# A change to a kernel

A Trainium2 kernel in raw Bass for eight cores. Each change is traced through the code before it is run; then its result is given, and at the end why.

## The inputs

From the reference program:

~~~python
D_MODEL = 1024
BATCH = 8
SEQ = 2048
DEPTH = 1
DEC_BATCH = 128
DEC_SEQ = 4
HG_HEADS = 4
HG_DK = 128
HG_DV = 128
HG_WIDTH = HG_HEADS * HG_DK
GDN_HEADS = 4
GDN_DK = 128
GDN_DV = 128
GDN_QK = GDN_HEADS * GDN_DK
GDN_V = GDN_HEADS * GDN_DV
CONV_W = 4
CONV_CH = 2 * GDN_QK + GDN_V
MEM_LEN = 256
MEM_HEADS = 4
MEM_HD = 128
MEM_WIDTH = MEM_HEADS * MEM_HD
N_BRANCH = 3
FF_RAW = -(-8 * D_MODEL // 3)
FFN_HIDDEN = -(-FF_RAW // 256) * 256
IN_WIDTH = 4 * HG_WIDTH + CONV_CH + GDN_V + 2 * GDN_HEADS + MEM_WIDTH + N_BRANCH * D_MODEL
CHUNK = 64
EPS = 1e-6
F32 = jnp.float32
def setup_inputs(seed: int = 0) -> dict:
    key = jax.random.key(seed)
    ks = iter(jax.random.split(key, 32))
    def nrm(shape, scale):
        return jax.random.normal(next(ks), shape, F32) * scale
    def gain(shape):
        return 1.0 + nrm(shape, 0.05)
    a_log = jnp.log(jax.random.uniform(next(ks), (DEPTH, GDN_HEADS), F32, 1.0, 16.0))
    dtv = jnp.exp(jax.random.uniform(next(ks), (DEPTH, GDN_HEADS), F32,
                                     math.log(1e-3), math.log(1e-1)))
    dt_bias = dtv + jnp.log(-jnp.expm1(-dtv))
    return {
        "x_prompt": nrm((BATCH, SEQ, D_MODEL), 1.0),
        "x_sample": nrm((DEC_BATCH, DEC_SEQ, D_MODEL), 1.0),
        "mem_prompt": nrm((BATCH, MEM_LEN, D_MODEL), 1.0),
        "cache_mem_k": nrm((DEPTH, DEC_BATCH, MEM_LEN, MEM_HEADS, MEM_HD), 1.0),
        "cache_mem_v": nrm((DEPTH, DEC_BATCH, MEM_LEN, MEM_HEADS, MEM_HD), 1.0),
        "state_hgrn": nrm((DEPTH, DEC_BATCH, HG_HEADS, HG_DK, HG_DV), 0.5),
        "state_gdn": nrm((DEPTH, DEC_BATCH, GDN_HEADS, GDN_DK, GDN_DV), 0.1),
        "state_gdn_conv": nrm((DEPTH, DEC_BATCH, CONV_W - 1, CONV_CH), 1.0),
        "hg_lb_logits": nrm((DEPTH + 1, HG_WIDTH), 0.5),
        "g_pre_mix": gain((DEPTH, D_MODEL)),
        "w_in": nrm((DEPTH, D_MODEL, IN_WIDTH), D_MODEL ** -0.5),
        "w_conv": nrm((DEPTH, CONV_W, CONV_CH), 0.5),
        "a_log": a_log,
        "dt_bias": dt_bias,
        "g_hg_out": gain((DEPTH, HG_WIDTH)),
        "g_gdn_out": gain((DEPTH, GDN_DV)),
        "g_mem": gain((DEPTH, D_MODEL)),
        "w_mem_kv": nrm((DEPTH, D_MODEL, 2 * MEM_WIDTH), D_MODEL ** -0.5),
        "w_br_hg": nrm((DEPTH, HG_WIDTH, D_MODEL), HG_WIDTH ** -0.5),
        "w_br_gdn": nrm((DEPTH, GDN_V, D_MODEL), GDN_V ** -0.5),
        "w_br_mem": nrm((DEPTH, MEM_WIDTH, D_MODEL), MEM_WIDTH ** -0.5),
        "w_out": nrm((DEPTH, D_MODEL, D_MODEL), D_MODEL ** -0.5),
        "g_post_mix": gain((DEPTH, D_MODEL)),
        "g_pre_ffn": gain((DEPTH, D_MODEL)),
        "w_ffn_in": nrm((DEPTH, D_MODEL, 2 * FFN_HIDDEN), D_MODEL ** -0.5),
        "w_ffn_out": nrm((DEPTH, FFN_HIDDEN, D_MODEL), FFN_HIDDEN ** -0.5),
        "g_post_ffn": gain((DEPTH, D_MODEL)),
    }
~~~

## The kernel

This version passes the check below. Parts that the changes do not touch are left out, as marked.

~~~python
import numpy as np
import ml_dtypes
import concourse.bass as bass
import concourse.mybir as mybir
from concourse.ap import AP
from concourse.bass_utils import run_bass_kernel_spmd
F32 = mybir.dt.float32
BF16 = mybir.dt.bfloat16
AF = mybir.ActivationFunctionType
ALU = mybir.AluOpType
NCORES = 8
D = 1024
# ... lines 13 to 16 left out
MEM = 256
FFH = 2816
INW = 7688
EPS = 1e-6
LN_HALF = float(np.log(0.5))
# ... lines 22 to 24 left out
def make_consts():
    c = {}
    s = np.arange(128)[:, None]
    t = np.arange(128)[None, :]
    s6 = np.arange(64)[:, None]
    t6 = np.arange(64)[None, :]
    same = s6 // 4 == t6 // 4
    def half(a):
        z = np.zeros((128, a.shape[1]), np.float32)
        z[:64] = a
        return z
    c["ident"] = np.eye(128)
# ... lines 37 to 50 stand in the diff
    c["scan_s"] = np.broadcast_to(np.arange(256)[None, :] % 4 != 0, (128, 256))
    c["cmneg"] = np.broadcast_to(-1.0 * (t6 // 4 == np.arange(16)[:, None]).reshape(1, 1024), (128, 1024))
    c["bm"] = s // 4 == np.arange(16)[None, :]
    u = np.arange(128)[None, :]
    t = np.arange(128)[:, None]
    for k in range(7):
        m = ((t >> (k + 1)) == (u >> (k + 1))) & ((t >> k) != (u >> k)) & (t > u)
        c["lm%d" % k] = m + np.eye(128)
    c["lm7"] = c["lm0"].T
# ... lines 60 to 64 left out
    arr = np.concatenate([np.asarray(a, np.float32) for a in c.values()], axis=1)
# ... lines 66 to 85 left out
def bc_mid(t_ap, n):
    return AP(t_ap.tensor, t_ap.offset, [list(t_ap.ap[0]), [0, n], list(t_ap.ap[1])])
# ... lines 88 to 103 left out
    def up(self, signal):
        stage = signal.split("_")[0] + "_" + self.name
        self.total[stage] = self.total.get(stage, 0) + 1
        if self.dry:
            sem, at = self.counts.setdefault(signal, (stage, []))
            assert sem == stage, signal
            at.append(self.total[stage])
        return self.sems[stage]
    def wait_ge(self, signal, val):
        if self.dry or val <= 0:
            return
        sem = signal
        if signal in self.counts:
            sem, at = self.counts[signal]
            val = at[val - 1]
        else:
            assert signal in self.sems or "ld" in signal or "st" in signal, signal
        if val > self.seen.get(sem, 0):
            self.h.wait_ge(self.sems[sem], val)
            self.seen[sem] = val
# ... lines 124 to 144 left out
def emit_program(counts, dry):
    nc = bass.Bass("TRN2", target_bir_lowering=False)
    S = Sems(nc)
# ... lines 148 to 184 left out
    PS = [nc.alloc_psum_tensor("psb%d" % i, [128, 512], F32) for i in range(8)]
    PSB = [p.bitcast(BF16) for p in PS]
# ... lines 187 to 189 left out
    sb = Mem(nc, SB_BASE)
# ... lines 191 to 195 left out
    def C(name, n=128, m=None):
        o, w = CONST_OFFS[name]
        return cst[0:n, o:o + (w if m is None else m)]
    ident = C("ident")
# ... lines 200 to 207 left out
    def setup_dve(e):
        h = e.h
        e.wait_ge("ld_vec", 16)
        h.tensor_tensor(out=vc("tmp4", 0, 4), in0=vc("l1", 0, 4), in1=vc("l0", 0, 4),
                        op=ALU.subtract).then_inc(e.up("su_l"), 1)
# ... lines 213 to 215 left out
        h.tensor_scalar(out=vc("tmp4", 0, 4), in0=vc("tmp4", 0, 4), scalar1=1.0, scalar2=None,
                        op0=ALU.add).then_inc(e.up("su_l"), 1)
# ... lines 218 to 220 left out
        h.tensor_scalar(out=vc("oml", 0, 4), in0=vc("lb", 0, 4), scalar1=-1.0, scalar2=1.0,
                        op0=ALU.mult, op1=ALU.add).then_inc(e.up("su_l"), 1)
# ... lines 223 to 231 left out
    def setup_act(e):
        e.wait_ge("su_l", 1)
        e.h.activation(out=vc("tmp4", 0, 4), in_=vc("tmp4", 0, 4), func=AF.Exp).then_inc(e.up("su_exp"), 1)
        e.wait_ge("ld_rows", 16)
        e.h.activation(out=rows[:, 8:16], in_=rows[:, 8:16], func=AF.Exp).then_inc(e.up("su_rows"), 1)
# ... lines 237 to 245 left out
    def norm_act(e, pre, bufs, tiles):
# ... lines 247 to 249 left out
        for r in range(n + 1):
            if r >= 1:
# ... lines 252 to 254 left out
                e.h.activation(out=stat[0:rows, 32 + t:33 + t], in_=stat[0:rows, t:t + 1], func=AF.Ln,
                               scale=1.0 / D, bias=EPS).then_inc(e.up(pre + "ln"), 1)
                e.wait_ge(pre + "ln", t + 1)
                e.h.activation(out=stat[0:rows, 64 + t:65 + t], in_=stat[0:rows, 32 + t:33 + t], func=AF.Exp,
                               scale=-0.5).then_inc(e.up(pre + "ex"), 1)
                e.wait_ge(pre + "ex", t + 1)
                e.wait_ge(pre + "tr", t - 2)
                e.h.activation(out=xs[t % 3][0:rows, :], in_=xb[t % 3][0:rows, :], func=AF.Copy,
                               scale=stat[0:rows, 64 + t:65 + t]).then_inc(e.up(pre + "xs"), 1)
# ... lines 264 to 268 left out
    def norm_pe(e, pre, bufs, tiles):
        e.wait_ge("ld_cst", 16)
        for t, (_, rows, _) in enumerate(tiles):
            e.wait_ge(pre + "xs", t + 1)
            e.wait_ge(pre + "out", t - 2)
            for k in range(8):
                ins = e.h.transpose(out=PSB[t % 3][:, k * 128:k * 128 + rows],
                                    in_=bufs[1][t % 3][0:rows, k * 128:(k + 1) * 128],
                                    identity=C("ident", rows, rows))
# ... lines 278 to 287 left out
    sb = Mem(nc, OFF_W)
# ... lines 289 to 297 left out
    glnv = sb("glnv", [128, 4, 128], F32)
# ... lines 299 to 303 left out
    qT = sb("qT", [128, 4, 128], BF16)
    knT = sb("knT", [128, 4, 128], BF16)
    vT = sb("vT", [128, 4, 128], BF16)
    sqk = sb("sqk", [128, 4, 128], BF16)
# ... lines 308 to 327 stand in the diff
    vbt_2 = [sb("vbt%d" % i, [128, 4, 128], BF16) for i in two]
    Tn = [sb("Tn%d" % i, [128, 4, 128], BF16) for i in two]
    PTb = [sb("PT%d" % i, [128, 4, 128], BF16) for i in two]
    Vb = sb("Vb", [128, 4, 128], BF16)
# ... lines 332 to 338 left out
    ogs_2 = [sb("ogs%d" % i, [128, 512], BF16) for i in two]
    hv_2 = [sb("hv%d" % i, [128, 512], BF16) for i in two]
# ... lines 341 to 343 left out
    eG_2 = [sb("heG%d" % i, [128, 4, 128], F32) for i in two]
    qt_2 = [sb("hqt%d" % i, [128, 4, 128], BF16) for i in two]
    kt_2 = [sb("hkt%d" % i, [128, 4, 128], BF16) for i in two]
    thg_2 = [sb("hthg%d" % i, [128, 512], F32) for i in two]
# ... lines 348 to 370 left out
    def h4(t, W, n=128):
        return t[0:n, :].rearrange("p (h t) -> p h t", h=4)[:, :, 0:W]
    def width(n):
        return 64 if n == 16 else 128
    def mk(name, n, m=None):
        return C(name + ("_s" if n == 16 else "_p"), width(n), m)
    HLAG = 1
    def of(pair, n):
        return pair[2 if n == 16 else n % 2]
    USES = []
    BANK = {}
    FREED = {
        "crt0": lambda n: ("a_crh", 1), "crt1": lambda n: ("a_crh", 2),
# ... lines 384 to 392 stand in the diff
    }
    def use(e, name, n):
        i = len(USES)
        if i >= 3:
            prev, m = USES[i - 3]
            e.wait_ge(*FREED[prev](m))
        USES.append((name, n))
        BANK[name, n] = i % 3
        return PS[i % 3]
    def bank(name, n):
        return PS[BANK[name, n]]
# ... lines 404 to 406 left out
        src, W = x_rows(n)
# ... lines 408 to 410 left out
        W = width(n)
# ... lines 412 to 416 left out
    def x_rs_act(e, n):
        W = width(n)
# ... lines 419 to 422 left out
        e.h.activation(out=xst[0:W, 34 + n:35 + n], in_=xst[0:W, 17 + n:18 + n], func=AF.Exp,
                       scale=-0.5).then_inc(e.up("x_rs"), 1)
    def x_xs_pool(e, n):
        W = width(n)
# ... lines 427 to 429 left out
    def x_tr_pe(e, n):
        W = width(n)
        use(e, "x", n)
        e.wait_ge("x_xs", n + 1)
        for k in range(8):
            ins = e.h.transpose(out=PSB[BANK["x", n]][:, k * 128:k * 128 + W], in_=xs[n % 2][0:W, k * 128:(k + 1) * 128],
                                identity=C("ident", W, W))
        ins.then_inc(e.up("x_tr"), 1)
    def x_out_dve(e, n):
        W = width(n)
# ... lines 440 to 446 left out
        W = width(n)
# ... lines 448 to 486 left out
        h.tensor_tensor(out=dgw[:, :, :], in0=AP(cst, CONST_OFFS["ident"][0], [[NCONST, 128], [0, 48], [1, 128]]),
                        in1=AP(vec, VC["w_conv"], [[NVEC, 128], [1, 48], [0, 128]]), op=ALU.mult)
# ... lines 489 to 496 left out
        W = width(n)
# ... lines 498 to 502 left out
    def g_exp_act(e, n):
        W = width(n)
        e.wait_ge("a_n8", n + 1)
        e.h.activation(out=l8[0:W, :], in_=n8[0:W, :], func=AF.Exp, scale=-1.0).then_inc(e.up("a_e8"), 1)
        e.wait_ge("a_e8", n + 1)
        e.h.activation(out=l8[0:W, :], in_=l8[0:W, :], func=AF.Ln, bias=1.0).then_inc(e.up("a_l8"), 1)
    def g_x8_dve(e, n):
        h = e.h
        W = width(n)
        e.wait_ge("a_pab", n + 1)
        b = bank("ab", n)
        e.wait_ge("a_gs", n)
        h.tensor_tensor(out=x8[0:W, 0:4], in0=b[0:W, 0:4], in1=rows[0:W, 0:4], op=ALU.add)
        h.tensor_scalar(out=x8[0:W, 4:8], in0=b[0:W, 4:8], scalar1=-1.0, scalar2=None, op0=ALU.mult).then_inc(e.up("a_xb"), 1)
        e.wait_ge("a_xb", n + 1)
        h.scalar_tensor_tensor(out=n8[0:W, :], in0=x8[0:W, :], scalar=-1.0, in1=x8[0:W, :], op0=ALU.mult,
                               op1=ALU.max).then_inc(e.up("a_n8"), 1)
    def g_gs_pool(e, n):
        h = e.h
        W = width(n)
        e.wait_ge("a_l8", n + 1)
        h.tensor_scalar(out=n8[0:W, :], in0=x8[0:W, :], scalar1=0.0, scalar2=None, op0=ALU.max).then_inc(e.up("a_g0"), 1)
        e.wait_ge("a_g0", n + 1)
        h.tensor_tensor(out=n8[0:W, :], in0=n8[0:W, :], in1=l8[0:W, :], op=ALU.add).then_inc(e.up("a_g1"), 1)
        e.wait_ge("a_g1", n + 1)
# ... lines 528 to 534 stand in the diff
        e.wait_ge("a_g4", n + 1)
        h.tensor_copy(out=gs[0:W, 1, :], in_=n8[0:W, :]).then_inc(e.up("a_g5"), 1)
        e.wait_ge("a_g5", n + 1)
        h.tensor_tensor(out=n8[0:W, :], in0=n8[0:W, :], in1=gs[0:W, 1, :], op=ALU.subtract).then_inc(e.up("a_g6"), 1)
        e.wait_ge("a_g6", n + 1)
        h.tensor_copy(out=gs[0:W, 2, :], in_=n8[0:W, :]).then_inc(e.up("a_gs"), 1)
    def project(e, n, g):
        h = e.h
        W = width(n)
        if n == 16 and g == 0:
            e.wait_ge("ld_crow", 16)
            for half in range(2):
                use(e, "crt%d" % half, n)
                pb = PSB[BANK["crt%d" % half, n]]
                for cc in range(6):
                    c = 6 * half + cc
                    ins = h.transpose(out=pb[:, cc * 48:(cc + 1) * 48], in_=crow[0:48, c * 128:(c + 1) * 128],
                                      identity=C("ident", 48, 48))
# ... lines 553 to 555 left out
        b = use(e, "c%d" % g, n)
# ... lines 557 to 562 left out
    def place_act(e, n, g):
# ... lines 564 to 571 left out
        if n == 16:
            h.activation(out=cx[:, 4 * g:4 * g + 4, :, 3:7],
                         in_=h4(b, 64).rearrange("p c (i t) -> p c i t", i=NS), func=AF.Copy).then_inc(e.up("a_cx"), 1)
        else:
            if n == 15:
                h.activation(out=ccv[:, 4 * g:4 * g + 4, :], in_=h4(b, 128)[:, :, 125:128],
                             func=AF.Copy).then_inc(e.up("a_ccv"), 1)
            h.activation(out=cext[:, 4 * g:4 * g + 4, 3:131], in_=h4(b, 128), func=AF.Copy).then_inc(e.up("a_cx"), 1)
    def history_dve(e):
        e.wait_ge("a_conv", 48)
        e.wait_ge("a_chd", 16)
        for half in range(2):
            e.wait_ge("a_crt", half + 1)
            src = PSB[BANK["crt%d" % half, 16]][:, 0:288].rearrange("p (c i j) -> p c i j", c=6, i=NS)
            e.h.tensor_copy(out=cx[:, 6 * half:6 * half + 6, :, 0:3], in_=src).then_inc(e.up("a_crh"), 1)
    def a_pe(e, n):
        h = e.h
        W = width(n)
        smp = n == 16
        xc = xc_3[n % 3]
        def proj4(name, col0):
            b = use(e, name, n)
            for cc in range(4):
                for k in range(8):
                    ins = h.matmul(b[:, cc * 128:cc * 128 + W], lhsT=wgd[:, k, col0 + cc * 128:col0 + (cc + 1) * 128],
                                   rhs=xc[:, k, 0:W], start=(k == 0), stop=(k == 7))
# ... lines 598 to 614 stand in the diff
            for cc in range(4):
                c = 4 * g + cc
                for j in range(4):
                    rhs = cx[:, c, :, j:j + 4] if smp else cext[:, c, j:j + W]
                    ins = h.matmul(b[:, cc * 128:cc * 128 + W], lhsT=dgw[:, j * 12 + c, :], rhs=rhs,
                                   start=(j == 0), stop=(j == 3))
            ins.then_inc(e.up("a_conv"), 1)
        if smp:
            for cb in range(3):
                b = use(e, "cv%d" % cb, n)
# ... lines 625 to 629 left out
        yield
        b = use(e, "gt", n)
        e.wait_ge("a_gs", n + 1)
        for part in range(3):
            h.matmul(b[0:W, 0:4], lhsT=mk("tri", n), rhs=gs[0:W, part, 0:4], start=(part == 0), stop=False)
# ... lines 635 to 641 stand in the diff
        b = use(e, "eb", n)
        for hd in range(4):
            for part in range(3):
                ins = h.matmul(b[:, hd * 128:hd * 128 + W], lhsT=row(part, hd, 128), rhs=mk("tri", n),
# ... lines 646 to 652 stand in the diff
        yield
        conv(2)
        yield
        yield
# ... lines 657 to 663 stand in the diff
        for hd in range(4):
            ins = h.transpose(out=PSB[BANK["vt", n]][0:W, hd * 128:(hd + 1) * 128], in_=vT[:, hd, 0:W], identity=ident)
        ins.then_inc(e.up("a_vt"), 1)
        if n < 16:
            g_ab_pe(e, n + 1)
        proj4("z", 1536).then_inc(e.up("a_pz"), 1)
        yield
        b = use(e, "ss", n)
        e.wait_ge("a_sqk", n + 1)
        for hd in range(4):
# ... lines 674 to 677 left out
        b = use(e, "kk", n)
        e.wait_ge("a_kn", n + 1)
        for hd in range(4):
# ... lines 681 to 687 left out
        for hd in range(4):
# ... lines 689 to 691 left out
        for hd in range(4):
# ... lines 693 to 698 left out
    def a_act(e, n):
        h = e.h
        W = width(n)
        smp = n == 16
        def silu(g):
            e.wait_ge("a_conv", 3 * n + g + 1)
            h.activation(out=th[:, 4 * g:4 * g + 4, 0:W], in_=h4(bank("v%d" % g, n), W), func=AF.Tanh,
                         scale=0.5).then_inc(e.up("a_th"), 1)
        if smp:
            for cb in range(3):
                e.wait_ge("a_pcv", cb + 1)
                h.activation(out=cvo[:, cb * 512:(cb + 1) * 512], in_=bank("cv%d" % cb, n)[0:64, :],
                             func=AF.Copy).then_inc(e.up("a_cvo"), 1)
        place_act(e, n, 2)
        yield
# ... lines 714 to 720 stand in the diff
        e.wait_ge("a_eb", n + 1)
# ... lines 722 to 730 stand in the diff
        if n + 2 <= 16:
            x_sq_act(e, n + 2)
        yield
        silu(2)
# ... lines 735 to 743 stand in the diff
        h.activation(out=of(zsg_2, n)[:, :, 0:W], in_=h4(bank("z", n), W), func=AF.Tanh, scale=0.5).then_inc(e.up("a_zt"), 1)
        yield
        e.wait_ge("a_ss", n + 1)
        h.activation(out=glnv[:, :, 0:W], in_=h4(bank("ss", n), W), func=AF.Ln, bias=4.0 * EPS).then_inc(e.up("a_lnr"), 1)
        e.wait_ge("a_lnr", n + 1)
        h.activation(out=glnv[:, :, 0:W], in_=glnv[:, :, 0:W], func=AF.Exp, scale=-0.5).then_inc(e.up("a_ln"), 1)
        yield
        if n < 16:
            g_exp_act(e, n + 1)
        if n + 2 <= 16:
            x_rs_act(e, n + 2)
# ... lines 755 to 763 left out
    def a_pool(e, n):
        h = e.h
        W = width(n)
# ... lines 767 to 774 left out
        h.tensor_tensor(out=of(sqq_2, n)[:, 0:4 * W].rearrange("p (h t) -> p h t", h=4), in0=qT[:, :, 0:W],
# ... lines 776 to 779 left out
            g_gs_pool(e, n + 1)
        yield
        yield
        yield
    def a_dve(e, n):
# ... lines 785 to 791 stand in the diff
            if g == 0:
                e.wait_ge("a_sqq", n)
            h.scalar_tensor_tensor(out=dst[g][:, :, 0:W], in0=th[:, 4 * g:4 * g + 4, 0:W], scalar=1.0,
                                   in1=h4(bank("v%d" % g, n), W), op0=ALU.add, op1=ALU.mult).then_inc(e.up("a_cst"), 1)
        yield
# ... lines 797 to 807 stand in the diff
        yield
        silu(2)
        if n < 15:
            e.wait_ge("a_conv", 3 * n + 3)
            h.tensor_copy(out=cext[:, :, 0:3], in_=cext[:, :, 128:131]).then_inc(e.up("a_chd"), 1)
# ... lines 813 to 820 left out
        h.tensor_tensor(out=of(vbt_2, n)[0:W, :, :], in0=PSB[BANK["vt", n]][0:W, 0:512].rearrange("p (h d) -> p h d", h=4),
# ... lines 822 to 825 left out
        h.scalar_tensor_tensor(out=zsg[:, :, 0:W], in0=zsg[:, :, 0:W], scalar=1.0, in1=h4(bank("z", n), W),
                               op0=ALU.add, op1=ALU.mult).then_inc(e.up("a_zst"), 1)
        yield
        e.wait_ge("a_ln", n + 1)
        h.tensor_tensor(out=knT[:, :, 0:W], in0=cact[:, :, 0:W], in1=glnv[:, :, 0:W], op=ALU.mult).then_inc(e.up("a_kn"), 1)
# ... lines 831 to 841 stand in the diff
        yield
        e.wait_ge("a_kt", n + 1)
        e.wait_ge("a_eg8", n + 1)
        pb = PSB[BANK["kt", n]]
        kv = pb[0:W, 0:512].rearrange("p (h d) -> p h d", h=4)
        h.tensor_tensor(out=kbg_2[n % 2][0:W, :, :], in0=kv, in1=bc_free(eg8[0:W, 0:4], 128), op=ALU.mult)
        h.tensor_tensor(out=of(khat_2, n)[0:W, :, :], in0=kv, in1=bc_free(eg8[0:W, 4:8], 128),
# ... lines 849 to 851 left out
        h.tensor_tensor(out=of(Aqk_2, n)[0:W, :, 0:W], in0=h4(bank("qk", n), W, W), in1=D1[0:W, :, 0:W],
                        op=ALU.mult).then_inc(e.up("a_A"), 1)
        yield
    def b_pe(e, n):
        h = e.h
# ... lines 857 to 875 stand in the diff
                ins = h.matmul(PS[3 + k % 2][0:T, hd * 128:hd * 128 + T], lhsT=NT[0:T, hd, 0:T], rhs=Tn[cur][0:T, hd, 0:T])
            ins.then_inc(e.up("b_v"), 1)
            yield
            e.wait_ge("b_V", 6 * n + k)
            if k == 1:
                e.wait_ge("b_P0", n + 1)
            else:
                e.wait_ge("b_Pc", 6 * n + k - 1)
            if k < K - 1:
                for hd in range(4):
                    ins = h.matmul(PS[4 - k % 2][0:T, hd * 128:hd * 128 + T], lhsT=PTb[cur][0:T, hd, 0:T], rhs=Vb[0:T, hd, 0:T])
                ins.then_inc(e.up("b_lt"), 1)
            for hd in range(4):
                ins = h.matmul(PS[3 + k % 2][0:T, hd * 128:hd * 128 + T], lhsT=Vb[0:T, hd, 0:T], rhs=PTb[cur][0:T, hd, 0:T])
# ... lines 890 to 892 left out
        PT = PT_s if smp else PTb[cur]
        e.wait_ge("b_Pc", 6 * n + K - 1)
        e.wait_ge("b_onl", n)
        for hd in range(4):
# ... lines 897 to 903 left out
        for hd in range(4):
# ... lines 905 to 911 left out
        for hd in range(4):
            ins = h.matmul(PS[7][:, hd * 128:(hd + 1) * 128], lhsT=of(khat_2, n)[0:T, hd, :], rhs=vnew[0:T, hd, :])
        ins.then_inc(e.up("b_s"), 1)
        e.wait_ge("k_nl", n - HLAG + 1)
        for hd in range(4):
            h.matmul(PS[5][:, hd * T:(hd + 1) * T], lhsT=vnew[0:T, hd, :], rhs=of(Aqk_2, n)[0:T, hd, 0:T],
                     start=True, stop=False)
            ins = h.matmul(PS[5][:, hd * T:(hd + 1) * T], lhsT=gSbf[:, hd, :], rhs=of(qh_2, n)[:, hd, 0:T],
# ... lines 920 to 925 left out
        h.matmul(PS[7][:, 0:4 * T], lhsT=ones, rhs=sq2[:, 0:4 * T], start=True, stop=False)
        h.matmul(PS[7][:, 0:4 * T], lhsT=ones, rhs=of(sqq_2, n)[:, 0:4 * T], start=False, stop=True).then_inc(e.up("b_om"), 1)
        yield
    def b_act(e, n):
        h = e.h
        T = width(n)
# ... lines 932 to 937 stand in the diff
            yield
            nxt = 1 - cur
            if k < K - 1:
                e.wait_ge("b_lt", 5 * n + k)
                h.activation(out=Tn[nxt][0:T, :, 0:T], in_=h4(PS[4 - k % 2], T, T), func=AF.Copy).then_inc(e.up("b_Tc"), 1)
            e.wait_ge("b_lp", 6 * n + k)
            h.activation(out=(PT_s if smp else PTb[nxt])[0:T, :, 0:T], in_=h4(PS[3 + k % 2], T, T), func=AF.Copy).then_inc(e.up("b_Pc"), 1)
# ... lines 945 to 947 left out
        h.activation(out=(nwT_s if smp else nwT)[:, :, 0:T], in_=h4(PS[7], T), func=AF.Copy,
                     scale=-1.0).then_inc(e.up("b_nw"), 1)
# ... lines 950 to 953 left out
        h.activation(out=vnew[0:T, :, :], in_=h4(PS[7], 128, T), func=AF.Copy).then_inc(e.up("b_vn"), 1)
        yield
        e.wait_ge("b_o", n + 1)
        m = 4 * T
        e.wait_ge("b_S32", 4 * n + 4)
        h.activation(out=gSbf[:, :, :], in_=gS32[:, :, :], func=AF.Copy).then_inc(e.up("b_Sbf"), 1)
        h.activation(out=sq2[:, 0:m], in_=PS[5][:, 0:m], func=AF.Square, scale=1.0 / OSC).then_inc(e.up("b_os"), 1)
# ... lines 961 to 963 left out
        h.activation(out=lnv2[:, 0:m], in_=PS[7][:, 0:m], func=AF.Ln, scale=OSC * OSC / 128,
                     bias=512.0 * EPS * EPS).then_inc(e.up("b_onl"), 1)
        e.wait_ge("b_onl", n + 1)
        h.activation(out=lnv2[:, 0:m], in_=lnv2[:, 0:m], func=AF.Exp, scale=-0.5).then_inc(e.up("b_one"), 1)
        yield
    def b_dve(e, n):
        h = e.h
# ... lines 971 to 985 stand in the diff
            h.tensor_tensor(out=Vb[0:T, :, 0:T], in0=h4(PS[3 + k % 2], T, T), in1=lm(k), op=ALU.mult).then_inc(e.up("b_V"), 1)
            yield
            yield
        yield
# ... lines 990 to 994 left out
        for hd in range(4):
            h.scalar_tensor_tensor(out=gS32[:, hd, :], in0=gS32[:, hd, :], scalar=egl_2[n % 2][:, hd:hd + 1],
                                   in1=PS[7][:, hd * 128:(hd + 1) * 128], op0=ALU.mult,
                                   op1=ALU.add).then_inc(e.up("b_S32"), 1)
        yield
        m = 4 * T
# ... lines 1001 to 1006 left out
        h.scalar_tensor_tensor(out=ogs_2[n % 2][:, 0:m].rearrange("p (h t) -> p h t", h=4),
                               in0=gt1[:, 0:m].rearrange("p (h t) -> p h t", h=4), scalar=vc("gghalf"),
                               in1=of(zsg_2, n)[:, :, 0:T], op0=ALU.mult, op1=ALU.mult).then_inc(e.up("b_og"), 1)
# ... lines 1010 to 1015 left out
        W = width(n)
# ... lines 1017 to 1046 left out
    def p_act(e, n):
        h = e.h
        W = width(n)
# ... lines 1050 to 1054 left out
        h.activation(out=of(hv_2, n)[0:W, :], in_=bank("hv", n)[0:W, :], func=AF.Copy).then_inc(e.up("p_v"), 1)
# ... lines 1056 to 1059 left out
        h.activation(out=of(thg_2, n)[:, 0:m].rearrange("p (h t) -> p h t", h=4), in_=h4(bank("hg", n), W), func=AF.Tanh,
                     scale=0.5).then_inc(e.up("p_thg"), 1)
# ... lines 1062 to 1065 left out
        h.activation(out=thf[:, 0:m].rearrange("p (h t) -> p h t", h=4), in_=h4(bank("hf", n), W), func=AF.Tanh,
                     scale=0.5).then_inc(e.up("p_thf"), 1)
# ... lines 1068 to 1070 left out
        h.activation(out=thf[:, 0:m], in_=hkk[:, 0:m], func=AF.Ln, scale=-1.0, bias=1.0).then_inc(e.up("p_lf"), 1)
# ... lines 1072 to 1074 left out
        h.activation(out=of(eG_2, n)[:, :, 0:W], in_=hG[:, 0:m].rearrange("p (h t) -> p h t", h=4),
                     func=AF.Exp).then_inc(e.up("p_eG"), 1)
        h.activation(out=thf[:, 0:m], in_=hG[:, 0:m], func=AF.Exp, scale=-1.0).then_inc(e.up("p_eN"), 1)
        yield
    def p_dve(e, n):
        h = e.h
        W = width(n)
# ... lines 1082 to 1086 left out
        h.scalar_tensor_tensor(out=thg[:, 0:m].rearrange("p (h t) -> p h t", h=4),
                               in0=thg[:, 0:m].rearrange("p (h t) -> p h t", h=4), scalar=1.0,
                               in1=h4(bank("hg", n), W), op0=ALU.add, op1=ALU.mult).then_inc(e.up("p_sg"), 1)
# ... lines 1090 to 1094 left out
        for hd in range(4):
# ... lines 1096 to 1103 left out
        h.tensor_tensor_scan(out=hG[:, 0:m], data0=sc, data1=thf[:, 0:m], initial=0.0, op0=ALU.mult,
                             op1=ALU.add).then_inc(e.up("p_G"), 1)
# ... lines 1106 to 1113 left out
        W = width(n)
# ... lines 1115 to 1119 left out
        for hd in range(4):
# ... lines 1121 to 1130 left out
    def k_pe(e, n):
        h = e.h
        T = width(n)
# ... lines 1134 to 1140 left out
        for hd in range(4):
# ... lines 1142 to 1145 left out
        for hd in range(4):
# ... lines 1147 to 1153 left out
        for hd in range(4):
# ... lines 1155 to 1178 left out
        h.matmul(PS[5][:, 0:4 * T], lhsT=ones, rhs=hsq[:, 0:4 * T]).then_inc(e.up("k_om"), 1)
        yield
    def k_act(e, n):
        h = e.h
        T = width(n)
# ... lines 1184 to 1188 left out
        h.activation(out=(ktok_s if smp else ktok)[0:T, :, :], in_=PSB[BANK["hk", n]][0:T, 0:512].rearrange("p (h d) -> p h d", h=4),
                     func=AF.Copy).then_inc(e.up("k_ktok"), 1)
# ... lines 1191 to 1194 left out
        for b in range(2):
            e.wait_ge("k_S2", 2 * n + b + 1)
            h.activation(out=hSbf[:, :, :], in_=hS32[:, :, :], func=AF.Copy).then_inc(e.up("k_Sb"), 1)
# ... lines 1198 to 1207 left out
        h.activation(out=hlnv[:, 0:m], in_=PS[5][:, 0:m], func=AF.Ln, scale=1.0 / 128, bias=EPS).then_inc(e.up("k_nl"), 1)
        e.wait_ge("k_nl", n + 1)
        h.activation(out=hlnv[:, 0:m], in_=hlnv[:, 0:m], func=AF.Exp, scale=-0.5).then_inc(e.up("k_one"), 1)
        yield
    def k_dve(e, n):
        h = e.h
        T = width(n)
# ... lines 1215 to 1223 left out
        for b in range(2):
# ... lines 1225 to 1227 left out
            h.tensor_tensor(out=hS32[:, :, :], in0=hS32[:, :, :], in1=h4(PS[5], 128), op=ALU.add).then_inc(e.up("k_S1"), 1)
# ... lines 1229 to 1291 left out
    sb = Mem(nc, OFF_MRG)
# ... lines 1293 to 1296 left out
    sb = Mem(nc, 131552)
    m_bufs = ([sb("mxt%d" % i, [128, D], F32) for i in range(2)], mxs, mxs, mnst)
    OFF_STREAM = 143840
    sb = Mem(nc, OFF_STREAM)
# ... lines 1301 to 1347 left out
    SC = 128.0 ** -0.5
# ... lines 1349 to 1415 left out
        for hd in range(4):
# ... lines 1417 to 1428 left out
    def kv_act(e):
# ... lines 1430 to 1435 left out
        for hd in range(4):
            e.wait_ge("m_pk", hd + 1)
            h.activation(out=KT[:, hd, :], in_=PS[hd % 2][:, 0:MEM], func=AF.Copy).then_inc(e.up("m_kt"), 1)
        for mt in range(2):
            for kv in range(2):
                e.wait_ge("m_pkv", 2 * mt + kv + 1)
                h.activation(out=kvo[:, kv, mt, :], in_=PS[2 + kv][:, :], func=AF.Copy).then_inc(e.up("m_kvo"), 1)
    def kv_dve(e):
# ... lines 1444 to 1452 left out
        h.tensor_copy(out=bmf[:, :], in_=C("bm")).then_inc(e.up("m_z"), 1)
# ... lines 1454 to 1502 left out
        W = gw(g)[1]
# ... lines 1504 to 1537 left out
    def merge_out_act(e, i):
        t0, W = gw(i // 8)
        e.wait_ge("g_ad", 2 * i + 2)
        e.h.activation(out=mrgT[:, i % 8, t0:t0 + W], in_=acc[i % 2][:, 0:W], func=AF.Copy, scale=0.5).then_inc(e.up("g_mo"), 1)
    def merge_act(e, g):
        h = e.h
        W = gw(g)[1]
        for fc in range(8):
            i = 8 * g + fc
            for b in range(3):
# ... lines 1548 to 1551 left out
                h.activation(out=thb[par][:, 0:W], in_=PS[par][:, 0:W], func=AF.Tanh, scale=0.5).then_inc(e.up("g_th"), 1)
# ... lines 1553 to 1557 left out
    def merge_dve(e, g):
        h = e.h
        W = gw(g)[1]
        for fc in range(8):
            i = 8 * g + fc
            for b in range(3):
# ... lines 1564 to 1574 left out
                h.scalar_tensor_tensor(out=dst[:, 0:W], in0=thb[par][:, 0:W], scalar=1.0, in1=PS[2 + par][:, 0:W],
                                       op0=ALU.add, op1=ALU.mult).then_inc(e.up("g_st"), 1)
                yield
    def merge_pool(e, g):
        h = e.h
        W = gw(g)[1]
        for fc in range(8):
            i = 8 * g + fc
            yield
            for b in (1, 2):
# ... lines 1585 to 1587 left out
                h.tensor_tensor(out=acc[i % 2][:, 0:W], in0=acc[i % 2][:, 0:W], in1=term[t % 2][:, 0:W],
                                op=ALU.add).then_inc(e.up("g_ad"), 1)
# ... lines 1590 to 1631 left out
    def mem_act(e, g):
        h = e.h
        for heads in mem_steps(g):
            for hd, j, r in heads:
                if r == 0:
                    e.wait_ge("m_q", j + 1)
                    e.wait_ge("m_s", j - 1)
                    h.activation(out=mqT[j % 2][:, :], in_=mb("q", j)[:, 0:256], func=AF.Copy,
                                 scale=-SC).then_inc(e.up("m_qT"), 1)
# ... lines 1641 to 1648 left out
                if r == 5:
                    e.wait_ge("m_tr", j + 1)
                    e.wait_ge("m_o", j - 1)
                    h.activation(out=ET[j % 2][:, :, :].rearrange("p c t -> p (c t)"), in_=mbb("t", j)[:, 0:512],
                                 func=AF.Copy).then_inc(e.up("m_ET"), 1)
# ... lines 1654 to 1697 left out
    def hst_act(e, u):
        h = e.h
        for r in range(10):
            if r < 2:
                e.wait_ge("ld_hs", 16 * (u + 1))
                e.wait_ge("bs_o", u)
                for ii in (2 * r, 2 * r + 1):
                    h.activation(out=S0bf[:, ii, :, :], in_=hS0[:, ii, :, :], func=AF.Copy).then_inc(e.up("ks_c"), 1)
            elif r < 4:
# ... lines 1707 to 1712 left out
                for ii in (2 * r - 4, 2 * r - 3):
                    i = 4 * u + ii
                    h.activation(out=hvm[0:64, ii, :], in_=hv_2[2][0:64, :], func=AF.Copy,
                                 scale=bmf[0:64, i:i + 1]).then_inc(e.up("ks_vm"), 1)
            elif r == 4:
                e.wait_ge("ks_o", u + 1)
                h.activation(out=oSh[:, :, 16 * u:16 * u + 16], in_=mb("ho", u)[:, 0:64].rearrange("p (h t) -> p h t", h=4),
                             func=AF.Copy).then_inc(e.up("ks_oc"), 1)
            yield
    def hst_dve(e, u):
        h = e.h
        for r in range(10):
            if 5 <= r < 9:
# ... lines 1726 to 1728 left out
                h.tensor_tensor(out=hS0[:, r - 5, :, :], in0=hS0[:, r - 5, :, :], in1=h4(mb("hs", i), 128),
                                op=ALU.add).then_inc(e.up("ks_a"), 1)
# ... lines 1731 to 1783 left out
    def gst_act(e, u):
# ... lines 1785 to 1787 left out
        for r in range(13):
# ... lines 1789 to 1798 left out
            elif 5 <= r < 7:
                e.wait_ge("bs_tr", u + 1)
                e.wait_ge("bs_S", 4 * u)
                for ii in (2 * r - 10, 2 * r - 9):
                    i = 4 * u + ii
                    h.activation(out=gvnm[0:64, ii, :], in_=mbb("gt", u)[0:64, 0:512], func=AF.Copy,
                                 scale=bmf[0:64, i:i + 1]).then_inc(e.up("bs_vm"), 1)
# ... lines 1806 to 1819 left out
                h.tensor_tensor(out=gS0[:, r - 9, :, :], in0=gS0[:, r - 9, :, :], in1=h4(mb("gs", i), 128),
                                op=ALU.add).then_inc(e.up("bs_add"), 1)
# ... lines 1822 to 1838 left out
        for hd in range(4):
# ... lines 1840 to 2024 left out
    sb = Mem(nc, OFF_STREAM)
# ... lines 2026 to 2082 left out
    def out_act(e):
# ... lines 2084 to 2086 left out
        for r in range(18):
            if r < 17:
# ... lines 2089 to 2096 left out
                h.activation(out=ostat[0:rows, 40 + r:41 + r], in_=ostat[0:rows, 40 + r:41 + r], func=AF.Ln,
                             scale=1.0 / D, bias=EPS).then_inc(e.up("o_r1"), 1)
                e.wait_ge("o_r1", r + 1)
                h.activation(out=ostat[0:rows, 40 + r:41 + r], in_=ostat[0:rows, 40 + r:41 + r], func=AF.Exp,
                             scale=-0.5).then_inc(e.up("o_rs"), 1)
            if r >= 1:
# ... lines 2103 to 2108 left out
                h.activation(out=ostat[0:rows, 80 + t:81 + t], in_=ostat[0:rows, 60 + t:61 + t], func=AF.Ln,
                             scale=1.0 / D, bias=EPS).then_inc(e.up("o_r2"), 1)
                e.wait_ge("o_r2", t + 1)
                h.activation(out=ostat[0:rows, 80 + t:81 + t], in_=ostat[0:rows, 80 + t:81 + t], func=AF.Exp,
                             scale=-0.5).then_inc(e.up("o_rt"), 1)
                e.wait_ge("o_rt", t + 1)
                e.wait_ge("o_tr", t - 1)
                h.activation(out=ohs[t % 2][0:rows, :], in_=hall[0:rows, t, :], func=AF.Copy,
                             scale=ostat[0:rows, 80 + t:81 + t]).then_inc(e.up("o_hs"), 1)
# ... lines 2118 to 2142 left out
    sb = Mem(nc, OFF_H)
# ... lines 2144 to 2151 left out
    sb = Mem(nc, SB_BASE)
# ... lines 2153 to 2353 left out
def kernel(**inputs):
# ... lines 2355 to 2392 left out
    R = res.results
    yp = np.stack([R[c]["y_prompt"] for c in range(NCORES)], 0)
    ys = np.concatenate([R[c]["y_sample"].reshape(NS, TS, D) for c in range(NCORES)], 0)
    mk = np.stack([R[c]["new_mem_k"].reshape(MEM, 4, 128) for c in range(NCORES)], 0)[None]
# ... lines 2397 to 2404 left out
~~~

## The check

Each version is built for the chip and then run in the instruction-level simulator with its race detector on. The run must end, and the outputs must be finite and agree with the reference within bounds. A version can fail by a data race, a semaphore race, a deadlock, NaN or inf, wrong values, a read of memory that it has not written, or a refusal by the build. The simulator fills memory that was never written with NaN and refuses most reads of bytes that still belong to an earlier tile.

## Change 1, to the kernel above

~~~diff
--- before.py
+++ after.py
@@ -37,14 +37,12 @@
     c["ones"] = np.ones((128, 128))
     c["tri_p"] = s <= t
     c["gt_p"] = s > t
-    c["ntri_p"] = -1.0 * (s <= t)
-    c["neg_p"] = np.where(s <= t, 0.0, -30000.0)
-    c["negs_p"] = np.where(s < t, 0.0, -30000.0)
+    c["capq_p"] = np.where(s <= t, 0.0, -30000.0)
+    c["capn_p"] = np.where(s > t, 0.0, 30000.0)
     c["tri_s"] = half((s6 <= t6) & same)
     c["gt_s"] = half((s6 > t6) & same)
-    c["ntri_s"] = half(-1.0 * ((s6 <= t6) & same))
-    c["neg_s"] = half(np.where((s6 <= t6) & same, 0.0, -30000.0))
-    c["negs_s"] = half(np.where((s6 < t6) & same, 0.0, -30000.0))
+    c["capq_s"] = half(np.where((s6 <= t6) & same, 0.0, -30000.0))
+    c["capn_s"] = half(np.where((s6 > t6) & same, 0.0, 30000.0))
     c["maskH_p"] = (s <= t) & (s // 64 == t // 64)
     c["maskH_s"] = half((s6 <= t6) & same)
     c["scan_p"] = np.broadcast_to(np.arange(512)[None, :] % 64 != 0, (128, 512))
@@ -308,20 +306,21 @@
     eGbc = sb("eGbc", [128, 4, 128], F32)
     D1 = sb("D1", [128, 4, 128], F32)
     T1 = sb("T1", [128, 4, 128], BF16)
-    NTr = sb("NTr", [128, 4, 128], BF16)
+    NT = sb("NT", [128, 4, 128], BF16)
     x8 = sb("x8", [128, 8], F32)
     n8 = sb("n8", [128, 8], F32)
     l8 = sb("l8", [128, 8], F32)
     r8 = sb("r8", [128, 8], F32)
     gs = sb("gs", [128, 3, 8], BF16)
     eg8 = sb("eg8", [128, 8], F32)
+    gcol = sb("gcol", [128, 12], F32)
     hb = sb("hb", [128, 4], F32)
     two = range(2)
     sqq_2 = [sb("sqq%d" % i, [128, 512], BF16) for i in two]
     egl_2 = [sb("egl%d" % i, [128, 4], F32) for i in two]
     qh_2 = [sb("qh%d" % i, [128, 4, 128], BF16) for i in two]
     zsg_2 = [sb("zsg%d" % i, [128, 4, 128], F32) for i in two]
-    NT_2 = [sb("NT%d" % i, [128, 4, 128], BF16) for i in two]
+    NN_2 = [sb("NN%d" % i, [128, 4, 128], BF16) for i in two]
     Aqk_2 = [sb("Aqk%d" % i, [128, 4, 128], BF16) for i in two]
     kbg_2 = [sb("kbg%d" % i, [128, 4, 128], BF16) for i in two]
     khat_2 = [sb("khat%d" % i, [128, 4, 128], BF16) for i in two]
@@ -384,9 +383,8 @@
         "c0": lambda n: ("a_cx", 3 * n + 1), "c1": lambda n: ("a_cx", 3 * n + 2), "c2": lambda n: ("a_cx", 3 * n + 3),
         "cv0": lambda n: ("a_cvo", 1), "cv1": lambda n: ("a_cvo", 2), "cv2": lambda n: ("a_cvo", 3),
         "v0": lambda n: ("a_cst", 3 * n + 1), "v1": lambda n: ("a_cst", 3 * n + 2), "v2": lambda n: ("a_cst", 3 * n + 3),
-        "z": lambda n: ("a_zst", n + 1), "ab": lambda n: ("a_xb", n + 1), "gt": lambda n: ("a_eg8", n + 1),
-        "ss": lambda n: ("a_lnr", n + 1), "eb": lambda n: ("a_eGbc", n + 1), "dd": lambda n: ("a_D", n + 1),
-        "t1": lambda n: ("a_T1", n + 1), "kk": lambda n: ("a_NTr", n + 1), "qk": lambda n: ("a_A", n + 1),
+        "z": lambda n: ("a_zst", n + 1), "ab": lambda n: ("a_xb", n + 1), "gt": lambda n: ("a_gc", n + 1),
+        "ss": lambda n: ("a_lnr", n + 1), "eb": lambda n: ("a_xN", n + 1), "kk": lambda n: ("a_Nr", n + 1), "qk": lambda n: ("a_A", n + 1),
         "kt": lambda n: ("a_kbt", n + 1), "vt": lambda n: ("a_vbt", n + 1), "x": lambda n: ("x_out", n + 1),
         "hv": lambda n: ("p_v", n + 1), "hf": lambda n: ("p_thf", n + 1), "hg": lambda n: ("p_sg", n + 1),
         "hq": lambda n: ("p_qt", n + 1), "hk": lambda n: ("k_ktok", n + 1),
@@ -528,7 +526,7 @@
         e.wait_ge("a_hb", n)
         h.tensor_tensor(out=r8[0:W, :], in0=n8[0:W, :], in1=rows[0:W, 8:16], op=ALU.mult).then_inc(e.up("a_g2"), 1)
         e.wait_ge("a_g2", n + 1)
-        e.wait_ge("a_pt1", n)
+        e.wait_ge("a_eb", n)
         h.tensor_copy(out=gs[0:W, 0, :], in_=r8[0:W, :]).then_inc(e.up("a_g3"), 1)
         e.wait_ge("a_g3", n + 1)
         h.tensor_tensor(out=n8[0:W, :], in0=r8[0:W, :], in1=gs[0:W, 0, :], op=ALU.subtract).then_inc(e.up("a_g4"), 1)
@@ -598,17 +596,6 @@
             return ins
         def row(part, col, m):
             return AP(gs, part * 8 + col, [[24, W], [0, m]])
-        def decays(name, neg):
-            b = use(e, name, n)
-            for hd in range(4):
-                o = b[0:W, hd * 128:hd * 128 + W]
-                for part in range(3):
-                    h.matmul(o, lhsT=row(part, hd, W), rhs=mk("tri", n), start=(part == 0), stop=False)
-                    h.matmul(o, lhsT=mk("ntri", n), rhs=row(part, hd, W), start=False, stop=False)
-                    if name == "t1":
-                        h.matmul(o, lhsT=row(part, 4 + hd, W), rhs=C("ident", W, W), start=False, stop=False)
-                ins = h.matmul(o, lhsT=C("ident", W, W), rhs=mk(neg, n), start=False, stop=True)
-            ins.then_inc(e.up("a_p" + name), 1)
         def conv(g):
             b = use(e, "v%d" % g, n)
             e.wait_ge("a_cx", 3 * n + g + 1)
@@ -635,7 +622,9 @@
         for part in range(3):
             h.matmul(b[0:W, 0:4], lhsT=C("ident", W, W), rhs=gs[0:W, part, 4:8], start=False, stop=(part == 2))
         for part in range(3):
-            ins = h.matmul(b[0:W, 4:8], lhsT=mk("gt", n), rhs=gs[0:W, part, 0:4], start=(part == 0), stop=(part == 2))
+            h.matmul(b[0:W, 4:8], lhsT=mk("gt", n), rhs=gs[0:W, part, 0:4], start=(part == 0), stop=(part == 2))
+        for part in range(3):
+            ins = h.matmul(b[0:W, 8:12], lhsT=mk("tri", n), rhs=gs[0:W, part, 0:4], start=(part == 0), stop=(part == 2))
         ins.then_inc(e.up("a_gt"), 1)
         conv(0)
         yield
@@ -646,7 +635,6 @@
                                start=(part == 0), stop=(part == 2))
         ins.then_inc(e.up("a_eb"), 1)
         yield
-        decays("dd", "neg")
         yield
         conv(1)
         yield
@@ -657,7 +645,6 @@
         if n < 16:
             x_tr_pe(e, n + 1)
         yield
-        decays("t1", "negs")
         yield
         use(e, "vt", n)
         e.wait_ge("a_cst", 3 * n + 3)
@@ -714,7 +701,10 @@
         e.wait_ge("a_gt", n + 1)
         e.wait_ge("a_kbt", n)
         e.wait_ge("a_vbt", n)
-        h.activation(out=eg8[0:W, :], in_=bank("gt", n)[0:W, 0:8], func=AF.Exp).then_inc(e.up("a_eg8"), 1)
+        e.wait_ge("a_xN", n)
+        h.activation(out=gcol[0:W, :], in_=bank("gt", n)[0:W, 0:12], func=AF.Copy).then_inc(e.up("a_gc"), 1)
+        e.wait_ge("a_gc", n + 1)
+        h.activation(out=eg8[0:W, :], in_=gcol[0:W, 0:8], func=AF.Exp).then_inc(e.up("a_eg8"), 1)
         h.activation(out=hb[0:W, :], in_=r8[0:W, 4:8], func=AF.Exp, bias=LN_HALF).then_inc(e.up("a_hb"), 1)
         silu(0)
         yield
@@ -722,9 +712,8 @@
         e.wait_ge("a_qh", min(n, 16))
         h.activation(out=(eGbc_s if smp else eGbc)[:, :, 0:W], in_=h4(bank("eb", n), W), func=AF.Exp).then_inc(e.up("a_eGbc"), 1)
         yield
-        e.wait_ge("a_pdd", n + 1)
-        e.wait_ge("a_A", n)
-        h.activation(out=D1[0:W, :, 0:W], in_=h4(bank("dd", n), W, W), func=AF.Exp).then_inc(e.up("a_D"), 1)
+        e.wait_ge("a_xD", n + 1)
+        h.activation(out=D1[0:W, :, 0:W], in_=D1[0:W, :, 0:W], func=AF.Exp).then_inc(e.up("a_D"), 1)
         yield
         silu(1)
         yield
@@ -735,9 +724,9 @@
         yield
         yield
         yield
-        e.wait_ge("a_pt1", n + 1)
-        e.wait_ge("a_NTr", n)
-        h.activation(out=T1[0:W, :, 0:W], in_=h4(bank("t1", n), W, W), func=AF.Exp).then_inc(e.up("a_T1"), 1)
+        e.wait_ge("a_xN", n + 1)
+        e.wait_ge("a_Nr", n)
+        h.activation(out=T1[0:W, :, 0:W], in_=glnv[0:W, :, 0:W], func=AF.Exp, scale=-1.0).then_inc(e.up("a_T1"), 1)
         yield
         e.wait_ge("a_pz", n + 1)
         e.wait_ge("b_og", n - 1)
@@ -785,7 +774,7 @@
         h = e.h
         W = width(n)
         smp = n == 16
-        zsg, NT = of(zsg_2, n), NT_2[n % 2]
+        zsg, NN = of(zsg_2, n), NN_2[n % 2]
         dst = (qT, cact, vT)
         def silu(g):
             e.wait_ge("a_th", 3 * n + g + 1)
@@ -797,11 +786,24 @@
         yield
         silu(0)
         yield
+        b = bank("eb", n)
+        e.wait_ge("a_eb", n + 1)
+        e.wait_ge("a_gc", n + 1)
+        e.wait_ge("a_A", n)
+        for hd in range(4):
+            ins = h.scalar_tensor_tensor(out=D1[0:W, hd, 0:W], in0=b[0:W, hd * 128:hd * 128 + W],
+                                         scalar=gcol[0:W, 8 + hd:9 + hd], in1=mk("capq", n), op0=ALU.subtract, op1=ALU.min)
+        ins.then_inc(e.up("a_xD"), 1)
+        e.wait_ge("a_kn", n)
+        e.wait_ge("a_eGbc", n + 1)
+        for hd in range(4):
+            ins = h.scalar_tensor_tensor(out=glnv[0:W, hd, 0:W], in0=b[0:W, hd * 128:hd * 128 + W],
+                                         scalar=gcol[0:W, hd:hd + 1], in1=mk("capn", n), op0=ALU.subtract, op1=ALU.max)
+        ins.then_inc(e.up("a_xN"), 1)
         yield
         yield
         silu(1)
         yield
-        e.wait_ge("a_eGbc", n + 1)
         h.tensor_tensor(out=of(qh_2, n)[:, :, 0:W], in0=qT[:, :, 0:W], in1=(eGbc_s if smp else eGbc)[:, :, 0:W], op=ALU.mult)
         if not smp:
             h.tensor_copy(out=egl_2[n % 2][:, :], in_=eGbc[:, :, 127]).then_inc(e.up("a_qh"), 1)
@@ -831,11 +833,11 @@
         yield
         e.wait_ge("a_kk", n + 1)
         e.wait_ge("a_T1", n + 1)
-        h.scalar_tensor_tensor(out=NTr[0:W, :, 0:W], in0=h4(bank("kk", n), W, W), scalar=-1.0, in1=T1[0:W, :, 0:W],
-                               op0=ALU.mult, op1=ALU.mult).then_inc(e.up("a_NTr"), 1)
-        e.wait_ge("a_NTr", n + 1)
-        h.tensor_tensor(out=NT[0:W, :, 0:W], in0=NTr[0:W, :, 0:W], in1=bc_mid(C("ident", W, W), 4),
-                        op=ALU.add).then_inc(e.up("a_NT"), 1)
+        h.scalar_tensor_tensor(out=NN[0:W, :, 0:W], in0=h4(bank("kk", n), W, W), scalar=-1.0, in1=T1[0:W, :, 0:W],
+                               op0=ALU.mult, op1=ALU.mult).then_inc(e.up("a_Nr"), 1)
+        e.wait_ge("a_Nr", n + 1)
+        h.tensor_tensor(out=NN[0:W, :, 0:W], in0=NN[0:W, :, 0:W], in1=bc_mid(C("ident", W, W), 4),
+                        op=ALU.add).then_inc(e.up("a_N"), 1)
         yield
         if n == 15:
             history_dve(e)
@@ -857,19 +859,20 @@
         T = width(n)
         smp = n == 16
         K = 2 if smp else 7
-        NT = NT_2[n % 2]
-        yield
-        e.wait_ge("a_NT", n + 1)
+        NN = NN_2[n % 2]
+        yield
+        e.wait_ge("a_N", n + 1)
         e.wait_ge("b_Tc", 5 * n)
-        e.wait_ge("b_T0", n)
+        e.wait_ge("b_Pc", 6 * n)
         for hd in range(4):
-            ins = h.transpose(out=PSB[3][0:T, hd * 128:hd * 128 + T], in_=NT[0:T, hd, 0:T], identity=C("ident", T, T))
-        ins.then_inc(e.up("b_l0"), 1)
+            ins = h.transpose(out=PSB[3][0:T, hd * 128:hd * 128 + T], in_=NN[0:T, hd, 0:T], identity=C("ident", T, T))
+        ins.then_inc(e.up("b_nt"), 1)
         yield
         cur = 0
         for k in range(1, K):
             if k == 1:
                 e.wait_ge("b_T0", n + 1)
+                e.wait_ge("b_NT", n + 1)
             else:
                 e.wait_ge("b_Tc", 5 * n + k - 1)
             for hd in range(4):
@@ -932,6 +935,9 @@
         smp = n == 16
         K = 2 if smp else 7
         yield
+        e.wait_ge("b_nt", n + 1)
+        h.activation(out=NT[0:T, :, 0:T], in_=PSB[3][0:T, 0:512].rearrange("p (h t) -> p h t", h=4)[:, :, 0:T],
+                     func=AF.Copy).then_inc(e.up("b_NT"), 1)
         yield
         cur = 0
         for k in range(1, K):
@@ -971,15 +977,15 @@
         T = width(n)
         smp = n == 16
         K = 2 if smp else 7
-        NT = NT_2[n % 2]
+        NN = NN_2[n % 2]
         def lm(k):
             return bc_mid(C("lm%d" % k, T, T), 4)
         yield
-        e.wait_ge("a_NT", n + 1)
-        h.tensor_tensor(out=PTb[0][0:T, :, 0:T], in0=NT[0:T, :, 0:T], in1=lm(7), op=ALU.mult).then_inc(e.up("b_P0"), 1)
-        e.wait_ge("b_l0", n + 1)
-        h.tensor_tensor(out=Tn[0][0:T, :, 0:T], in0=PSB[3][0:T, 0:512].rearrange("p (h t) -> p h t", h=4)[:, :, 0:T],
-                        in1=lm(0), op=ALU.mult).then_inc(e.up("b_T0"), 1)
+        e.wait_ge("a_N", n + 1)
+        h.tensor_tensor(out=Tn[0][0:T, :, 0:T], in0=NN[0:T, :, 0:T], in1=lm(0), op=ALU.mult).then_inc(e.up("b_T0"), 1)
+        e.wait_ge("b_nt", n + 1)
+        h.tensor_tensor(out=PTb[0][0:T, :, 0:T], in0=PSB[3][0:T, 0:512].rearrange("p (h t) -> p h t", h=4)[:, :, 0:T],
+                        in1=lm(7), op=ALU.mult).then_inc(e.up("b_P0"), 1)
         yield
         for k in range(1, K):
             e.wait_ge("b_v", 6 * n + k)
~~~

### Trace

1. The diff, hunk by hunk.
 - Constants: `ntri`, `neg`, `negs` go; `capq` (0 / -30000) and `capn` (0 / +30000) come, 128 columns each.
 - Buffers: `NTr` becomes a single `NT`, `NT_2` becomes `NN_2`, and `gcol` [128,12] F32 is added.
 - `FREED`: `gt` is freed by `a_gc`, `eb` by `a_xN`, `kk` by `a_Nr`; `dd` and `t1` vanish.
 - Pool: the `gs` overwrite waits `a_eb` instead of `a_pt1`.
 - PE stage a: `decays` goes; a third `gt` group fills columns 8:12.
 - ACT stage a: copies `gt` into `gcol`, takes `eg8` from it, and applies Exp to `D1` in place and to `glnv`.
 - DVE stage a: eight `scalar_tensor_tensor` on bank `eb`; `NN` replaces `NTr`/`NT`.
 - Stage b: PE transposes `NN` into bank 3 (`b_nt`); ACT copies it to `NT`; DVE makes `Tn[0]` from `NN` and `PTb[0]` from bank 3.

2. Are the formulas the same? `eb[p,t]` is G_t on every partition, and `gcol[:,8:12]` is G_p. `D1 = min(G_t - G_p, capq)` keeps p <= t and otherwise falls to at most -30000, so Exp gives 0. `gcol[:,0:4]` is G_p plus the `gs[4:8]` log term. `max(G_t - that, capn)` followed by `scale=-1.0` gives exp(G_p + log term - G_t) for p > t and exp(-30000) = 0 elsewhere. No positive overflow arises, since the max comes before Exp. `NN` is the lower triangle and `lm0` is the lower mask, so `Tn[0]` needs no transpose; `lm7 = lm0.T` fits the transposed `PTb[0]`. The values agree. For n = 16, W = 64 and the `_s` masks select groups of four.

3. Are the new operands legal? The DVE operation has one PSUM tensor (`eb`), a [P,1] fp32 SBUF scalar and an SBUF constant, all starting at partition 0. The Trainium skill (PSUM) allows one PSUM tensor input. The three `gt` groups are closed one after another over disjoint columns, so a later start does not damage a finished sum. This closes.

4. `gs` and `gcol` lifetimes. On PE the last printed reader of `gs` is the `eb` group, after `gt`, so `a_eb` covers both. ACT waits `e.wait_ge("a_xN", n)` before rewriting `gcol`; `a_xN` rides on the last DVE reader of tile n-1, which follows the `xD` reads on the same queue. `eg8` is guarded by `a_kbt`. Bank `gt` now has one reader, the `a_gc` copy, so its release is right.

5. `glnv` is borrowed. DVE writes it after `a_kn` n, the last printed reader of the previous tile. ACT reads it for T1 after `a_xN`, then writes it with Ln later on the same strict-FIFO engine. `knT` waits `a_ln`. `D1`: `xD` waits `a_A` n, and ACT Exp waits `a_xD`. T1 waits `a_Nr` n. No gap shows.

6. Does a cycle appear? ACT: `a_gc`, silu(0), `eGbc` (waits `a_eb`, `a_qh` n), then `a_xD`. DVE: silu(0), `xD` (waits `a_eb`, `a_gc`), `xN` (waits `a_eGbc`). ACT reaches `eGbc` before it needs `xD`, and DVE needs `eGbc` only after `xD`. `eb` is released by `a_xN` without needing a later PE group. No cycle.

7. Stage b buffers. The transposes wait `b_Pc` 6n: for n = 1 that is 6, the k = 6 read of PS[3+0] = bank 3, so bank 3 is clear of tile 0. `NT` is rewritten by ACT after its own final `b_Pc`, whose `b_lp` follows the last `b_v` on PE. `Tn[0]` lost the wait `b_l0`; its last read is k = 5, and DVE already passed `b_v` at k = 6 of the previous tile. `PTb[0]` now waits `b_nt`, later on PE than the old tile's uses. At k = 1 bank 3 is rewritten by `b_lt` after `b_NT` and `b_P0`, both waited. Writes are ordered.

8. Who shares bank 3 while reading? After `b_nt`, ACT runs `h.activation(out=NT..., in_=PSB[3]...)` gated by `e.wait_ge("b_nt", n + 1)`. DVE runs `tensor_tensor(out=PTb[0]..., in0=PSB[3]...)` gated by the same `e.wait_ge("b_nt", n + 1)`. For n = 0 both are released by the same increment. Is there an edge between `b_NT` and `b_P0`? DVE waits no `b_NT` and ACT no `b_P0`; only PE waits for both. The two reads of bank 3, partitions 0:128, are unordered. The Trainium skill (PSUM) states that ScalarE and VectorE reading the same bank and quadrant at once collide, read against read included, and that nothing arbitrates.

9. The same question for `eb`. ACT's `eGbc` reads the bank after `a_eb` and `a_qh`. The four DVE `xD` operations read the same bank after `a_eb`, `a_gc`, `a_A` n. The wait `e.wait_ge("a_eGbc", n + 1)` stands after `xD`, before `xN`, so only `xN` is ordered. At n = 0 ACT goes from tanh silu(0) to `eGbc`, while DVE finishes its silu(0) product and enters `xD`: neither waits on the other. The suspicion stands. In the earlier version `eb` had one reader and bank 3 was read by DVE alone.

10. Space: five 128-column constant blocks per variant fall to four, and `gcol` adds 48 bytes; growth is not a concern.

11. Weighing: arithmetic, lifetimes, releases and progress hold. What remains is two pairs of unordered ACT and DVE reads of one PSUM bank, on `eb` and on bank 3, the latter released by a single semaphore. If the checker counts read against read as a bank conflict, as the hardware does, the run should stop there at an early tile; were it to count only writes, the version would be expected to pass. The forecast is a PSUM bank conflict, with real doubt on that point.

Verdict before the run: it fails with a data race (chance of passing: 42 in 100).

### Result

The version failed with a data race.

~~~text
PsumBankConflict: PSUM bank conflict (core 0): DVE READ(psb1) and the earlier Activation READ(psb1) both use PSUM bank 1, partitions 0-31, and nothing orders them: the earlier instruction is Activation instruction #18 and engine DVE is only synchronized with Activation instructions through #17.
Prior Instruction I-17059 : ACT Activation out=[dt.float32@eGbc_67_set:[[512, 128], [1, 512]]] in=[dt.float32@psb1_set:[[512, 128], [1, 512]], 0, 1, 0] func=ActivationFunctionType.Exp  update:S[a_act]++1
Current Instruction I-20772 : DVE TensorScalarPtr out=[dt.float32@D1_68_set:[[512, 128], [1, 128]]] in=[dt.float32@psb1_set:[[512, 128], [1, 128]], dt.float32@gcol_77_set+8:[[12, 128], [1, 1]], dt.bfloat16@cst_43_set+512:[[4048, 128], [1, 128]]] op0=AluOpType.subtract reverse0=False op1=AluOpType.min reverse1=False apply_transpose=False is_tensor_scalar_addr=False is_scalar_tensor_tensor=True is_tensor_tensor_scan=False negate_second_output=False 
~~~

## Trying a fix

Step 9 found it: ACT #18, the Exp into `eGbc`, and the DVE write of `D1` both read `psb1`, bank `eb`, while DVE is synchronized only through #17. The wait on `a_eGbc` must precede `xD`. Step 8's bank 3 pair needs `b_NT` before `b_P0`.

~~~diff
--- before.py
+++ after.py
@@ -790,4 +790,5 @@
         e.wait_ge("a_eb", n + 1)
         e.wait_ge("a_gc", n + 1)
+        e.wait_ge("a_eGbc", n + 1)
         e.wait_ge("a_A", n)
         for hd in range(4):
@@ -796,5 +797,4 @@
         ins.then_inc(e.up("a_xD"), 1)
         e.wait_ge("a_kn", n)
-        e.wait_ge("a_eGbc", n + 1)
         for hd in range(4):
             ins = h.scalar_tensor_tensor(out=glnv[0:W, hd, 0:W], in0=b[0:W, hd * 128:hd * 128 + W],
@@ -985,4 +985,5 @@
         h.tensor_tensor(out=Tn[0][0:T, :, 0:T], in0=NN[0:T, :, 0:T], in1=lm(0), op=ALU.mult).then_inc(e.up("b_T0"), 1)
         e.wait_ge("b_nt", n + 1)
+        e.wait_ge("b_NT", n + 1)
         h.tensor_tensor(out=PTb[0][0:T, :, 0:T], in0=PSB[3][0:T, 0:512].rearrange("p (h t) -> p h t", h=4)[:, :, 0:T],
                         in1=lm(7), op=ALU.mult).then_inc(e.up("b_P0"), 1)
~~~

Each DVE read of the two banks now follows the ACT read. `eGbc` needs `a_eb` and the earlier tile's `a_qh`, not `xD`; the `NT` copy needs `b_nt`, not `b_P0`, so neither edge closes a printed cycle. No buffer grows. The risk is the left-out interleaving of the stages, where the DVE wait for `b_NT` might meet an opposite wait, or a further fault that the first stop hid. Chance of passing: 84 in 100.

The patched version failed with a data race.

~~~text
RaceCondition: Single-core race (core 0)
WRITE(glnv_56) without proper synchronization with prior op READ(glnv_56) which is Activation instruction #23, but this WRITE is only synchronized with Activation instructions through #22.
Prior Instruction I-17070 : ACT Activation out=[dt.bfloat16@T1_69_set:[[512, 128], [1, 512]]] in=[dt.float32@glnv_56_set:[[512, 128], [1, 512]], 0, -1, 0] func=ActivationFunctionType.Exp  update:S[a_act]++1
Current Instruction I-17074 : ACT Activation out=[dt.float32@glnv_56_set:[[512, 128], [1, 512]]] in=[dt.float32@psb2_set:[[512, 128], [1, 512]], 0.000004, 1, 0] func=ActivationFunctionType.Ln  update:S[a_act]++1
~~~

### A second try, on top of the first

The first fault is gone and one that it hid now shows; that cause was right. The new message names two ACT instructions on `glnv`. #23 is the Exp that writes `T1` and reads `glnv` with `scale=-1.0`. The Ln from bank `ss`, `psb2`, then rewrites `glnv`, synchronized with ACT only through #22. Between them ACT waits for `a_ss`, and `a_T1` is first waited for by DVE, for `NN`, after the Ln. Change 1 set it off by making T1 read `glnv` instead of bank `t1`; step 5 let queue order stand for completion. The Ln needs a wait for `a_T1` at n + 1, which ACT itself raises earlier. Other new rewrites have completion waits: `xN` has `a_kn`, `gcol` has `a_xN`, `D1` has `a_A`, and `T1` has `a_Nr`.

~~~diff
--- before.py
+++ after.py
@@ -734,4 +734,5 @@
         yield
         e.wait_ge("a_ss", n + 1)
+        e.wait_ge("a_T1", n + 1)
         h.activation(out=glnv[:, :, 0:W], in_=h4(bank("ss", n), W), func=AF.Ln, bias=4.0 * EPS).then_inc(e.up("a_lnr"), 1)
         e.wait_ge("a_lnr", n + 1)
~~~

The wait lets the T1 Exp finish its read of `glnv` before the Ln writes it. The Exp stands earlier in ACT's own order and depends on nothing after the Ln, so no cycle can arise, and no count or space changes. The first run stopped in an early tile, so later tiles, the n = 16 path and the bank 3 handover are still unproved; left-out readers of the borrowed buffers are the remaining doubt. Chance of passing: 83 in 100.

The patched version passed the check.

The run confirms all three added or moved waits together, at all tiles, in the simulator; the patched version was not run on a chip. It cures both faults and keeps the change. It gives up two overlaps: the `D1` group with the `eGbc` Exp, and the `PTb[0]` product with the `NT` copy. No run reported the bank 3 pair, so that hunk is not proven alone.

## Why change 1 failed

Two rules decide. By the message and the Trainium skill's PSUM page, two engines on one bank and quadrant must be ordered, read against read included; a shared wait on PE orders neither reader after the other. By the second run's message, the detector wants a completion wait or an explicit drain between an ACT read of SBUF and the next ACT write of the same bytes; queue order is not enough for it.

Before the change, ACT alone read bank `eb`, DVE alone read the transposed block in bank 3, and `T1` came from bank `t1`, so the Ln overwrote no pending input.

A chip could be harmed by the first fault, where the two reads overlap in time: that page measures colliding reads mostly returning wrong data, with status 1004. For the second, no run shows what a chip would do.

The trace in hindsight. The forecast was right, by the real cause: step 9 found the reported pair and step 8 a second pair of the same kind. The patched version orders both. Step 11's doubt, whether read against read counts, is settled: the message reports two READs.

Step 5's "No gap shows" is false. It took ACT's strict FIFO as enough between the T1 read of `glnv` and the Ln, and the first try's run was refused on that pair. Step 11's "lifetimes ... hold" falls with it.

Step 1, "128 columns each", and step 10, "five 128-column constant blocks per variant", are false for the `_s` constants: `t6` spans 64, so `capq_s` and `capn_s` are 64 columns wide. The shrinkage still holds.

Step 9, "bank 3 was read by DVE alone", is false: at odd k ACT reads `PS[4 - k % 2]`, bank 3, into `Tn[nxt]`. It holds only for the transposed block. Step 7's `cur` alternation rests on left-out lines.

To carry over. When a change gives a PSUM bank a second reading engine in the same quadrant, check that a wait, direct or through a chain, orders one read after the other, since a shared wait on the producer leaves the two reads unordered; when it borrows a buffer, check that such a wait, or on the same engine a wait or an explicit drain, also orders the next write after the completion of the new read.
